# A change to a kernel

A Trainium2 kernel in raw Bass. Each change is traced through the code before it is run; then its result is given, and at the end why.

## The inputs

From the reference program:

~~~python
D_MODEL = 1024
BATCH = 1
SEQ = 1024
DEPTH = 2
DEC_BATCH = 8
DEC_SEQ = 1
PAST_LEN = 4096
PAGE_SIZE = 128
N_A_LAYERS = DEPTH // 2
N_B_LAYERS = DEPTH - N_A_LAYERS
HEAD_DIM = 64
A_GROUPS = ((128, 1), (512, 4), (2048, 16))
N_GROUPS = len(A_GROUPS)
A_HEADS = D_MODEL // (2 * HEAD_DIM)
B_HEADS = D_MODEL // HEAD_DIM
B_KV_HEADS = 2
B_WINDOW = 128
D_FF = 2816
CONV_W = 3
ROPE_THETA = 10000.0
EPS = 1e-6
BLOCK = 128
kernel_name = "yoco_dilated_swa_sink_convffn_step"
_drawn_inputs = setup_inputs
def setup_inputs(seed: int = 0) -> dict:
    key = jax.random.key(seed)
    ks = iter(jax.random.split(key, 40))
    def nrm(shape, scale):
        return scale * jax.random.normal(next(ks), shape, jnp.float32)
    def gain(shape):
        return 1.0 + 0.05 * jax.random.normal(next(ks), shape, jnp.float32)
    def a_cache(window):
        return nrm((N_A_LAYERS, DEC_BATCH, 2, min(window, PAST_LEN), A_HEADS, HEAD_DIM), 1.0)
    tap_bias = (jnp.arange(CONV_W) == CONV_W - 1).astype(jnp.float32)[None, :, None]
    return {
        "x_prompt": nrm((BATCH, SEQ, D_MODEL), 1.0),
        "x_sample": nrm((DEC_BATCH, DEC_SEQ, D_MODEL), 1.0),
        "cache_a_kv_w128": a_cache(A_GROUPS[0][0]),
        "cache_a_kv_w512": a_cache(A_GROUPS[1][0]),
        "cache_a_kv_w2048": a_cache(A_GROUPS[2][0]),
        "cache_b_kv": nrm((DEC_BATCH, 2, min(B_WINDOW, PAST_LEN), B_KV_HEADS, HEAD_DIM), 1.0),
        "state_ffn_conv": nrm((DEPTH, DEC_BATCH, CONV_W - 1, 2 * D_FF), 1.0),
        "attn_norm_g": gain((DEPTH, D_MODEL)),
        "ffn_norm_g": gain((DEPTH, D_MODEL)),
        "a_w_in": nrm((N_A_LAYERS, D_MODEL, 3 * N_GROUPS * A_HEADS * HEAD_DIM), D_MODEL ** -0.5),
        "a_q_norm_g": gain((N_A_LAYERS, N_GROUPS, HEAD_DIM)),
        "a_k_norm_g": gain((N_A_LAYERS, N_GROUPS, HEAD_DIM)),
        "a_w_out": nrm((N_A_LAYERS, A_HEADS * HEAD_DIM, D_MODEL), (A_HEADS * HEAD_DIM) ** -0.5),
        "b_kv_norm_g": gain((D_MODEL,)),
        "b_w_kv": nrm((D_MODEL, 2 * B_KV_HEADS * HEAD_DIM), D_MODEL ** -0.5),
        "b_k_norm_g": gain((HEAD_DIM,)),
        "b_w_q": nrm((N_B_LAYERS, D_MODEL, B_HEADS * HEAD_DIM), D_MODEL ** -0.5),
        "b_q_norm_g": gain((N_B_LAYERS, HEAD_DIM)),
        "b_sinks": nrm((N_B_LAYERS, B_HEADS), 1.0),
        "b_w_out": nrm((N_B_LAYERS, B_HEADS * HEAD_DIM, D_MODEL), (B_HEADS * HEAD_DIM) ** -0.5),
        "ffn_w_up": nrm((DEPTH, D_MODEL, 2 * D_FF), D_MODEL ** -0.5),
        "ffn_conv_w": nrm((DEPTH, CONV_W, 2 * D_FF), 0.3) + tap_bias,
        "ffn_conv_b": nrm((DEPTH, 2 * D_FF), 0.02),
        "ffn_w_down": nrm((DEPTH, D_FF, D_MODEL), D_FF ** -0.5),
    }
def setup_inputs(seed=0):
    import zlib
    import numpy as np
    out = dict(_drawn_inputs(seed))
    spreads = {}
    factors = {'a_q_norm_g': 7.068, 'b_q_norm_g': 8.0, 'b_sinks': 7.785}
    for name, (base, spread) in spreads.items():
        noise = np.random.default_rng([zlib.crc32(name.encode()), seed]).standard_normal(out[name].shape)
        drawn = base * np.exp(spread * noise) if base else spread * noise
        out[name] = __import__('jax').numpy.asarray(drawn.astype(out[name].dtype))
    for name, factor in factors.items():
        out[name] = (out[name] * factor).astype(out[name].dtype)
    return out
~~~

## The kernel

This version passes the check below. Parts that the changes do not touch are left out, as marked.

~~~python
from contextlib import ExitStack
import numpy as np
import concourse.bass as bass
from concourse import mybir
F32 = mybir.dt.float32
F32R = mybir.dt.float32r
BF16 = mybir.dt.bfloat16
ALU = mybir.AluOpType
ACT = mybir.ActivationFunctionType
AX_X = mybir.AxisListType.X
P = 128
D = 1024
KC = D // P
SEQ = 1024
NS = 8
# ... lines 16 to 22 left out
GROUPS = ((128, 1), (512, 4), (2048, 16))
NG = len(GROUPS)
A_PAIRS = 4
B_CHUNKS = 8
EPS = 1e-6
SCALE = HD ** -0.5
# ... lines 29 to 56 left out
        half = m % HD < HD // 2
# ... lines 58 to 82 left out
def build(nc, a, outs):
    with ExitStack() as ctx:
# ... lines 85 to 106 left out
        cw = sb("cw", [P, 2, 4, 2 * FC])
        st_T = sb("st_T", [P, 2, NS, 4 * FC])
# ... lines 109 to 115 stand in the diff
        ident = cst[:, C_ID:C_ID + P]
        ones = cst[:, C_ONES:C_ONES + P]
        blk, rot = head_ops[:, 0, :], head_ops[:, 1, :]
        def carve(*sizes):
            at, views = 0, []
            for s in sizes:
                views.append(arena[:, at:at + s])
                at += s
            assert at <= ARENA, at
            return views
        scratch = nc.dram_tensor("scratch", [46, P, T], F32).ap()
        stats = nc.dram_tensor("stats", [2, NG, 32, P], F32).ap()
# ... lines 128 to 184 left out
        class Dilated:
            def __init__(self):
# ... lines 187 to 197 left out
                self.out_dve = sem("a_out_dve")
                self.pv = sem("a_pv")
                self.o_act = sem("a_o_act")
                self.o_dve = sem("a_o_dve")
                self.k_out = [sem(f"a_k_out{i}") for i in range(2)]
                self.v_out = [sem(f"a_v_out{i}") for i in range(2)]
                self.st_out = sem("a_st_out")
                self.st_in = sem("a_st_in")
                self.w_step = sem("a_w_step")
                self.w_exp = sem("a_w_exp")
# ... lines 208 to 211 left out
        DA = Dilated()
# ... lines 213 to 256 left out
        ZA, ZB = Sample("sa", 4), Sample("sb", 2)
# ... lines 258 to 262 left out
        def load(sp, src, u0, m=0, i=0):
            slot, u, _ = unit_at(u0, m, i)
# ... lines 265 to 275 left out
        def split_lo(pool, u0, m=0, i=0):
            slot, u, _ = unit_at(u0, m, i)
# ... lines 278 to 506 left out
        def proj_main(pe, c, k, u0, m, i, t):
            slot, u, _ = unit_at(u0, m, i)
# ... lines 509 to 526 left out
        def proj_evac(act, c, k, u0, m, i, t, gain):
            _, u, _ = unit_at(u0, m, i)
# ... lines 529 to 700 left out
        def out_main(pe, n, banks, u0, half, kcs, parts, done):
            slot, u, _ = unit_at(u0)
# ... lines 703 to 804 left out
        def up_pe(pe, unit, k):
            slot, u, _ = unit_at(*unit)
# ... lines 807 to 906 left out
        def conv_dve(v, l, n, which, ch, s, products):
# ... lines 908 to 913 left out
            v.tensor_scalar(c[:, 0:T], u[:, 2:U1], w[2], w[3], ALU.mult, ALU.add).then_inc(conv_step, 1)
# ... lines 915 to 918 left out
            v.scalar_tensor_tensor(cs, state[1], w[1], cs, ALU.mult, ALU.add).then_inc(conv_step, 1)
# ... lines 920 to 923 left out
            v.scalar_tensor_tensor(cs, state[0], w[0], cs, ALU.mult, ALU.add).then_inc(conv_out, 1)
        def gated_dve(v, z, e):
# ... lines 926 to 928 left out
            v.tensor_tensor(fbuf, cv, ebuf, ALU.mult).then_inc(f_raw, 1)
            v.wait_ge(fhi_ready, z.f + e + 1)
            v.tensor_tensor(f_lo[:, e, :], fbuf, f_hi[:, e, :].bitcast(F32), ALU.subtract).then_inc(flo_ready, 1)
# ... lines 932 to 993 left out
        def tails_sp(sp, l):
# ... lines 995 to 997 left out
            for s in range(NS):
                r = 2 * FC * (s % 2)
                sp.dma_start(outs["ffn_conv_sample"][l, s, 1].rearrange("(c f) -> c f", f=P),
# ... lines 1001 to 1008 stand in the diff
        s_qh, s_ql = [x[0:NS, 4:6, :].rearrange("p k t -> p (k t)")[:, 0:NG * CROW] for x in (xh, xl)]
        s_sel = xh[0:NS, 6, 0:NS * P].rearrange("p (s n) -> p s n", n=P)
        s_cols = u_tail[:, 3:10, :].rearrange("p a c -> p (a c)")[:, 0:36 * NS].rearrange("p (c s) -> p c s", s=NS)
# ... lines 1012 to 1018 stand in the diff
        a_s, a_pt, a_vt, a_mix, a_st, a_e, a_min, a_stat = carve(
            3 * 1024, 5 * T - 3 * 1024, 2 * 8 * 192, SEQ, 6 * P, 3 * P, P, 2 * 96)
# ... lines 1021 to 1024 left out
        a_st = a_st[0:16, :].rearrange("p (g w n) -> p g w n", g=NG, w=2)
        a_e = a_e[0:16, :].rearrange("p (g n) -> p g n", g=NG)
        a_min = a_min[0:16, :]
        a_turn = u_tail[0:96, 0:3, :].rearrange("p a c -> p (a c)")[:, 0:P]
        a_og = [rope[:, 0, 0:SEQ], rope[:, 1, 0:SEQ], rinv[:, 0:SEQ]]
        k_stage = [w_raw[:, 1, 0:512], w_raw[:, 1, 512:1024]]
        assert U_AOUT % RING == 0
        def first_a(x):
            return 10 * (x // NG) + A_FIRST[x % NG]
        def last_a(x):
            return first_a(x) + A_LEN[x % NG] - 1
        def group_a(u):
# ... lines 1037 to 1042 stand in the diff
            x, v = group_a(u)
            g = x % NG
            if g == 0:
# ... lines 1046 to 1060 left out
        def masked_to(u):
            return sum(2 * len(tiles_a(n)) for n in range(u + 1))
        def jobs_at(k):
# ... lines 1064 to 1076 stand in the diff
                names += [("t", k - 2, 0), ("t", k - 2, 1)]
            return names
        ON_ACT = {"v": False, "k": False, "stat": True, "w": False, "sq": False}
        order_a, job_a, evacs_a = [], {}, [0, 0]
        for step in range(A_STEPS):
            for name in jobs_at(step):
                on_act = name[2] == 0 if name[0] == "t" else ON_ACT[name[0]]
# ... lines 1084 to 1089 stand in the diff
        A_TAIL = 43
        def wait_emptied(eng, name):
            _, on_act, count = job_a[name]
            eng.wait_ge(DA.out_act if on_act else DA.out_dve, count)
        def wait_bank_a(pe, name):
            n = job_a[name][0]
            if n >= 2:
                wait_emptied(pe, order_a[n - 2])
            else:
                pe.wait_ge(acc_evac, 3 * CH_B)
        def wait_job(eng, name):
            eng.wait_ge(DA.job, job_a[name][0] + 1)
# ... lines 1102 to 1161 left out
                sp.wait_ge(DA.kq_lo, 2 * (x - 2) + 1)
            sp.dma_start(raw_a(x, "k"), rows_in_scratch(1, x)).then_inc(DA.k_in[(x + 1) % 2], 16)
# ... lines 1164 to 1173 stand in the diff
                    if k == (first_a(x - 1) + 2 if x > 1 else -3):
                        if x > 1:
# ... lines 1176 to 1179 left out
                if k == 30:
                    sp.dma_start(s_cols, scratch[0:A_CHUNKS, :, SEQ:T].rearrange("c p t -> p c t")).then_inc(ZA.cols, 16)
                for x in starting(k - 2):
                    i, g = divmod(x, NG)
                    wait_emptied(sp, ("v", x, 1))
                    for t in range(NTILE):
                        heads = a_vt[:, x % 2, t, :].rearrange("p (a d) -> p a d", d=HD)[:, 0:3:2, :]
                        to = outs_g[g][0, 0, 1].rearrange("t (j h) d -> t j h d", h=2)[:, i]
                        if g == 0 and t == NTILE - 1:
                            sp.dma_start(to, heads).then_inc(DA.v_out[x % 2], 16)
                        elif g == 1 and t % 2:
                            sp.dma_start(to.rearrange("(n r) h d -> r n h d", r=4)[t // 2], heads) \
                                .then_inc(DA.v_out[x % 2], 16)
# ... lines 1193 to 1209 stand in the diff
                    to = stats[i % 2]
                    sp.dma_start(to[0], a_turn[0:32, :]).then_inc(DA.st_out, 16)
                    for q in range(4):
                        sp.dma_start(to[1].rearrange("a (x r n) -> r a x n", x=2, r=4)[q]
                                     .rearrange("(a y) x n -> a (y x) n", y=4),
                                     a_turn[32 + q:64:4, :].rearrange("p (x n) -> p x n", x=8)).then_inc(DA.st_out, 16)
                    for q in range(4):
                        sp.dma_start(to[2, 8 * q:8 * q + 8].rearrange("b (s n) -> s b n", s=8),
                                     a_turn[64 + 8 * q:72 + 8 * q, :].rearrange("p (b n) -> p b n", b=8)) \
# ... lines 1219 to 1225 stand in the diff
                if k in (39, 40, 41):
                    wait_job(sp, ("t", k - 2, 1))
# ... lines 1228 to 1252 left out
        def key_rows_pe(pe, n):
            _, g, t0, cnt = K_JOBS[n % 4]
            x = NG * (n // 4) + g
            landed_a(pe, x, "k")
            wait_bank_a(pe, ("k", n))
            for e in range(cnt):
                mm = pe.transpose(bank_a(("k", n))[:, P * e:P * e + P],
                                  raw_a(x, "k")[:, P * (t0 + e):P * (t0 + e) + P], ident)
            mm.then_inc(DA.job, 1)
        def stats_pe(pe, i):
            pe.wait_ge(DA.exped, masked_to(10 * i + 9))
            pe.wait_ge(DA.masked, masked_to(10 * i + 9))
# ... lines 1265 to 1271 stand in the diff
                    mm = pe.matmul(bank_a(("w", i, g, half))[:, P * e:P * e + P].rearrange("p (n s) -> p s n", s=8),
                                   sel[:, 4 * half + e, :], a_e[:, g, :], start=True, stop=True)
                mm.then_inc(DA.job, 1)
        def turn_a_pe(pe, u, e):
            wait_bank_a(pe, ("t", u, e))
            pe.wait_ge(DA.exped, masked_to(u - 1) + (e + 1) * len(tiles_a(u)))
            for h in range(2):
                for b, _, _ in turns_a(u, e):
                    mm = pe.transpose(bank_a(("t", u, e))[:, 2 * P * h + P * b:2 * P * h + P * b + P],
# ... lines 1281 to 1290 left out
        def values_a_pe(pe, u):
            x, v = group_a(u)
            g = x % NG
            for e in range(2):
# ... lines 1295 to 1312 left out
                mm.then_inc(DA.pv, 1)
        def sample_rows_pe(pe, g):
            pe.wait_ge(ZA.cols, 16)
            wait_bank_a(pe, ("sq", g))
            for e in range(4):
                mm = pe.transpose(bank_a(("sq", g))[0:NS, P * e:P * e + P], s_cols[:, 4 * g + e, :], ident)
            mm.then_inc(DA.job, 1)
        def sample_rows_dve(v_, g):
            q = slice(CROW * g, CROW * g + CROW)
            wait_job(v_, ("sq", g))
            if g == 0:
                v_.wait_ge(DA.scored, last_a(A_GRP - 2) + 1)
            v_.tensor_copy(s_qh[:, q], bank_a(("sq", g))[0:NS, :]).then_inc(ZA.kt, 1)
            v_.wait_ge(ZA.kt, g + 1)
            v_.tensor_tensor(s_ql[:, q], bank_a(("sq", g))[0:NS, :], s_qh[:, q].bitcast(F32), ALU.subtract) \
                .then_inc(DA.out_dve, 1)
        def attn_a_pe(pe, k0, k1):
# ... lines 1330 to 1343 stand in the diff
                    scores_a_pe(pe, k + 1)
                if 0 <= k - 2 < A_UNITS:
                    turn_a_pe(pe, k - 2, 0)
                    turn_a_pe(pe, k - 2, 1)
                if 0 <= k - 3 < A_UNITS:
# ... lines 1349 to 1352 left out
        def mask_a_dve(v_, u, e):
# ... lines 1354 to 1364 left out
            for _, t, _, _, c, w in tiles[per * e:per * e + per]:
                m0 = 4 * P if g == 2 else 2 * P * g + 2 * P - w
                mask = masks[:, m0:m0 + w]
                for h in range(2):
                    v_.tensor_tensor_reduce(a_s[:, u % 3, h, c:c + w], acc[:, 2 * (u % 2) + h, c:c + w], mask,
                                            scale=-SCALE, scalar=top[:], op0=ALU.add, op1=ALU.min,
                                            accum_out=stat_col(i, g, 0, h, t)).then_inc(DA.masked, 1)
        def value_rows_dve(v_, x):
            for half in range(2):
                wait_job(v_, ("v", x, half))
                if x >= 2:
                    v_.wait_ge(DA.pv, 2 * (last_a(x - 2) + 1))
                    v_.wait_ge(DA.v_out[x % 2], 16 * sum((1, 4, 8)[y % NG] for y in range(x % 2, x, 2)))
                v_.tensor_copy(a_vt[:, x % 2, 4 * half:4 * half + 4, :]
                               .rearrange("p t (a b) -> p t a b", b=HD)[:, :, 0:3:2, :],
                               bank_a(("v", x, half)).rearrange("p (t a b) -> p t a b", t=4, a=2)) \
                    .then_inc(DA.out_dve, 1)
        def o_evac(eng, copy, x, half, done):
# ... lines 1383 to 1390 left out
            else:
                if i and g:
                    eng.wait_ge(DA.mixed, 4 * i - 2)
                copy(a_og[g][:, HALF * half:HALF * half + HALF], aux[:, half, :]).then_inc(done, 1)
        def probs_a(eng, copy, u, e, done):
# ... lines 1396 to 1399 left out
            if u >= 2:
                eng.wait_ge(DA.pv, 2 * (u - 2) + e + 1)
            b0 = turns_a(u, e)[0][0]
# ... lines 1403 to 1434 stand in the diff
                wait_job(v_, ("w", i, g, half))
                v_.wait_ge(DA.o_act, NG * i + g + 1)
                v_.wait_ge(DA.o_dve, NG * i + g + 1)
                if g == 0:
                    v_.wait_ge(DA.o_lo, 2 * i)
                v_.tensor_tensor(a_og[g][:, cols] if g else a_mix[:, cols], a_og[g][:, cols],
                                 bank_a(("w", i, g, half)), ALU.mult).then_inc(DA.out_dve, 1)
# ... lines 1442 to 1452 stand in the diff
                    if k == last_a(x) + 4:
                        v_.wait_ge(DA.pv, 2 * (last_a(x) + 1))
                        o_evac(v_, v_.tensor_copy, x, 1, DA.o_dve)
                if k < A_UNITS:
                    mask_a_dve(v_, k, 0)
                if k == 0:
# ... lines 1459 to 1480 stand in the diff
            if x >= NG:
                act.wait_ge(DA.scored, last_a(x - NG) + 1)
            elif x:
                act.wait_ge(w_used, U_AOUT)
            for to, of in zip(views_a(x, what, hi, True), views_a(x, what, raw_a(x, what), False)):
                ins = act.copy(to, of)
            ins.then_inc(DA.kq_hi, 1)
        def split_a_lo(pool, x, what):
            hi, lo = rows_a(x, what)
            pool.wait_ge(DA.kq_hi, 2 * x + (what == "q") + 1)
            for to, of, h in zip(views_a(x, what, lo, True), views_a(x, what, raw_a(x, what), False),
                                 views_a(x, what, hi, True)):
                ins = pool.tensor_tensor(to, of, h.bitcast(F32), ALU.subtract)
            ins.then_inc(DA.kq_lo, 1)
        def exps_a_act(act, u, e):
# ... lines 1496 to 1499 left out
            for n in range(per * e, per * e + per):
                _, t, _, _, c, w = tiles[n]
                for h in range(2):
                    act.wait_ge(DA.masked, masked_to(u - 1) + 2 * n + h + 1)
                    y = a_s[:, u % 3, h, c:c + w]
                    act.activation(y, y, ACT.Exp, bias=stat_col(i, g, 0, h, t), scale=-1.0,
                                   accum_out=stat_col(i, g, 1, h, t)).then_inc(DA.exped, 1)
        def stats_act(act, i):
# ... lines 1508 to 1510 left out
            act.copy(a_turn, bank_a(("stat", i))[0:96, 0:P]).then_inc(DA.out_act, 1)
        def mixed_act(act, i, half):
            cols = slice(HALF * half, HALF * half + HALF)
# ... lines 1514 to 1522 stand in the diff
                    exps_a_act(act, k, 0)
# ... lines 1524 to 1562 stand in the diff
                        pool.tensor_tensor(xl[:, i, cols], a_mix[:, cols], xh[:, i, cols].bitcast(F32),
                                           ALU.subtract).then_inc(DA.o_lo, 1)
        b_vt, b_s, b_pt, b_vrow = carve(2 * 8 * 192, 16 * 260, 4 * 512, SEQ)
# ... lines 1566 to 1568 left out
        b_negm, b_den, b_rec = [x.rearrange("p (v e h) -> p v e h", v=4, e=2)
                                for x in carve(10 * T + 10 * NS + 256, 16, 16, 16)[1:]]
# ... lines 1571 to 1575 left out
        def attn_b_sp(sp):
            sp.wait_ge(w_used, U_BQ + B_CHUNKS)
            kv_rows = scratch[A_CHUNKS:A_CHUNKS + 2]
            def keys(kv):
                for h in range(2):
                    sp.dma_start(f_lo[HD * h:HD * h + HD, kv, 0:SEQ].bitcast(F32),
                                 kv_rows[0, HD * kv:HD * kv + HD, 0:SEQ]).then_inc(WB.k_in[kv], 16)
# ... lines 1583 to 1587 left out
            sp.dma_start(b_vrow, kv_rows[1, :, 0:SEQ]).then_inc(WB.v_in, 16)
# ... lines 1589 to 1592 left out
            for c in range(B_CHUNKS):
                sp.wait_ge(WB.pv, 8 * c + 1)
# ... lines 1595 to 1606 left out
        def split_b_lo(v, n):
            hi, lo = kq_split(*split_order()[n])
            v.wait_ge(WB.kq_hi, n + 1)
            v.tensor_tensor(lo, lo.bitcast(F32), hi.bitcast(F32), ALU.subtract).then_inc(WB.kq_lo, 1)
# ... lines 1611 to 1616 left out
        def scores_b_pe(pe, u):
            c, v, kv = unit_b(u)
            if v == 0:
                pe.wait_ge(WB.kq_lo, split_order().index(("q", c)) + 1)
# ... lines 1621 to 1624 left out
            for e in range(2):
                t = 2 * v + e
                cols = key_cols(t)
# ... lines 1628 to 1649 left out
        def values_b_pe(pe, u):
            c, v, kv = unit_b(u)
            for e in range(2):
                t = 2 * v + e
                wait_probs_out(pe, u, e)
                if t % 4 == 0 and c:
                    pe.wait_ge(WB.o_lo, 2 * c + t // 4 - 1)
# ... lines 1657 to 1679 left out
        def mask_b_dve(v_, u):
# ... lines 1681 to 1686 left out
            for e in range(2):
                t = 2 * v + e
                cols = key_cols(t)
                v_.wait_ge(WB.scored, 2 * u + 2)
                for h in range(2):
                    mask = masks[:, 5 * P + cols.start:5 * P + cols.stop]
                    v_.tensor_tensor_reduce(b_s[:, v, e, h, cols],
                                            acc[:, 2 * (u % 2) + h, 2 * P * e + cols.start:2 * P * e + 2 * P], mask,
                                            scale=-SCALE, scalar=neg_sink[:, 2 * c + h:2 * c + h + 1],
                                            op0=ALU.add, op1=ALU.min, accum_out=b_negm[:, v, e, h:h + 1]) \
                        .then_inc(WB.masked, 1)
        def attn_b_dve(v_):
# ... lines 1699 to 1710 left out
            for k in range(UNITS_B + 5):
# ... lines 1712 to 1720 left out
                if 0 <= k - 4 < UNITS_B and (k - 4) % 2:
                    c, b = divmod((k - 4) // 2, 2)
                    v_.wait_ge(WB.o_hi, 2 * c + b + 1)
                    v_.tensor_tensor(xl[:, c, 512 * b:512 * b + 512], aux[:, b, :],
                                     xh[:, c, 512 * b:512 * b + 512].bitcast(F32), ALU.subtract).then_inc(WB.o_lo, 1)
                if 0 <= k - 2 < UNITS_B and k % 2:
                    probs_out(v_, v_.tensor_copy, k - 2, 1, WB.pt_second_dve)
        def scale_b(eng, u, e, h, done):
            x = b_s[:, u % 4, e, h, key_cols(2 * (u % 4) + e)]
            eng.tensor_scalar(x, x, b_rec[:, u % 4, e, h:h + 1], None, ALU.mult).then_inc(done, 1)
# ... lines 1731 to 1735 left out
        def probs_out(eng, copy, u, e, done):
            t = 2 * (u % 4) + e
            eng.wait_ge(WB.turned, 2 * u + e + 1)
            if u >= 2:
                eng.wait_ge(WB.pv, 2 * u + e - 3)
            cols = key_cols(t)
            to, of = [x.rearrange("p (h c) -> p h c", h=2)[:, :, cols] for x in
                      (b_pt[:, 2 * (u % 2) + e, :], acc[:, 4 + e, :])]
            copy(to, of).then_inc(done, 1)
        def attn_b_act(act):
            split_b_act(act, 0)
            split_b_act(act, 1)
            for k in range(UNITS_B + 5):
                if 0 <= k - 4 < UNITS_B and (k - 4) % 2:
                    c, b = divmod((k - 4) // 2, 2)
                    act.wait_ge(WB.pv, 8 * c + 4 * b + 4)
# ... lines 1752 to 1776 left out
        def cache_rows_sp(sp, n):
# ... lines 1778 to 1781 left out
            elif m >= 0:
                sp.wait_ge(ZA.pe, m - STEPS_A + 1)
            src = caches[g][0, 2 * s2:2 * s2 + 2, w].rearrange("s (n d) h e -> n d s (h e)", d=GROUPS[g][1])
            sp.dma_start(s_ring[n % RS], src[:, 0]).then_inc(ZA.cache[n % RS], 16)
        def sample_a_sp(sp):
            sp.wait_ge(DA.pv, 2 * A_UNITS)
            cache_rows_sp(sp, 3)
            for x in range(2):
                sp.wait_ge(DA.k_out[x], 16 * 2 * A_PAIRS)
                sp.wait_ge(DA.v_out[x], 16 * 13 * A_PAIRS // 2)
            for n in (2, 3, 4):
                load(sp, wcols(w_aout, n % 4, 2 * P), U_AOUT + n)
            sp.wait_ge(DA.o_lo, 2 * A_PAIRS)
# ... lines 1795 to 1799 left out
            for w2 in range(2):
                for g2 in range(NG):
                    sp.dma_start(out_caches[g2][0, :, w2, GROUPS[g2][0] - 1].rearrange("s h d -> s (h d)"),
                                 s_kvn[0:NS, CROW * (3 * w2 + g2):CROW * (3 * w2 + g2) + CROW]).then_inc(ZA.out, 16)
        def spread_pe(pe, n):
# ... lines 1805 to 1807 left out
            else:
                pe.wait_ge(DA.masked, masked_to(A_UNITS - 1))
                wait_emptied(pe, ("sq", NG - 1))
                pe.wait_ge(ZA.prep, 1)
# ... lines 1812 to 1814 left out
                                   x[:, CROW * g:CROW * g + CROW], start=x is s_qh, stop=x is s_ql)
            mm.then_inc(ZA.spread, 1)
# ... lines 1817 to 1823 stand in the diff
            for g in range(NG):
                for h in range(2):
# ... lines 1826 to 1831 stand in the diff
                if 0 <= n - FIRST < PIECES // 2:
                    aout_first_pe(pe, n - FIRST)
                b = n - (STEPS_A - 2 * NG)
                if b >= 0:
                    if b:
                        pe.wait_ge(ZA.kept, b)
                    for e in range(4):
                        mm = pe.transpose(aux[0:NS, 0, P * e:P * e + P], s_cols[:, 12 + 4 * b + e, :], ident)
                    mm.then_inc(ZA.moved, 1)
            pe.wait_ge(ZA.summed, STEPS_A)
# ... lines 1842 to 1865 left out
            for g in range(NG):
                for c in range(4):
                    mm = pe.matmul(acc[:, 3, 16 * c:16 * c + 16].rearrange("p (s h) -> p s h", h=2),
                                   s_kvn[0:NS, CROW * (3 + g) + P * c:CROW * (3 + g) + P * c + P],
                                   s_D[0:NS, 64 * g:64 * g + 64].rearrange("p (h c s) -> p c s h", h=2, c=4)[:, c],
                                   start=False, stop=True, skip_group_check=True)
            mm.then_inc(ZA.pe, 1)
        def head_sums(v, n):
            g, s2 = divmod(n, NS // 2)
            to = s_stc.rearrange("p (g h c s) -> p g s c h", g=NG, h=2, s=NS)
            v.wait_ge(ZA.multiplied, n + 1)
            for e in range(2):
                ins = v.tensor_reduce(to[:, g, 2 * s2 + e], s_mul[n % 2][:, 512 * e:512 * e + 512]
                                      .rearrange("p (c h d) -> p c h d", h=2, d=HD), AX_X, ALU.add)
            ins.then_inc(ZA.summed, 1)
# ... lines 1881 to 1893 stand in the diff
                    v.wait_ge(ZA.summed, n - 1)
                v.tensor_tensor(s_mul[n % 2].rearrange("p (a n) -> p a n", a=2), s_ring[n % RS],
                                acc[:, 2 * n % 4:2 * n % 4 + 2, :], ALU.mult).then_inc(ZA.multiplied, 1)
                if n:
# ... lines 1898 to 1903 stand in the diff
            v.tensor_copy(s_all[0:64, 384:387], aux[0:64, 1, 0:NG]).then_inc(ZA.step, 1)
            v.wait_ge(ZA.step, 2)
            v.tensor_reduce(s_red[0:64, 0:1], s_all[0:64, :], AX_X, ALU.max).then_inc(ZA.step, 1)
            v.wait_ge(ZA.step, 3)
            v.tensor_scalar(s_red[0:64, 1:2], s_red[0:64, 0:1], -SCALE, None, ALU.mult).then_inc(ZA.step, 1)
            v.wait_ge(ZA.act, 1)
            v.reciprocal(s_red[0:64, 3:4], s_red[0:64, 2:3]).then_inc(ZA.step, 1)
            v.wait_ge(ZA.step, 5)
            v.tensor_scalar(s_all[0:64, :], s_all[0:64, :], s_red[0:64, 3:4], None, ALU.mult).then_inc(ZA.step, 1)
# ... lines 1913 to 1919 left out
            v.tensor_copy(s_pT, acc[:, 1, 0:192]).then_inc(ZA.step, 1)
            v.tensor_copy(s_D[0:NS, :], acc[0:NS, 2, 0:192]).then_inc(ZA.step, 1)
            for n in range(PIECES // 2, PIECES):
                aout_first_dve(v, n)
            v.wait_ge(ZA.pe, STEPS_A + 1)
# ... lines 1925 to 1930 left out
            v.tensor_tensor(xl[:, 0:4, SEQ:T], s_of.rearrange("p (c s) -> p c s", s=NS),
                            xh[:, 0:4, SEQ:T].bitcast(F32), ALU.subtract).then_inc(ZA.fin, 1)
        def sample_a_act(act):
            split_ahead(act, U_AOUT)
            act.wait_ge(DA.o_lo, 2 * A_PAIRS)
            for b in range(2 * NG):
# ... lines 1937 to 1939 left out
                act.copy(s_kvn[0:NS, CROW * b:CROW * b + CROW], aux[0:NS, 0, :]).then_inc(ZA.kept, 1)
            split_ahead(act, U_AOUT + 2)
            act.wait_ge(ZA.step, 4)
            act.activation(s_all[0:64, :], s_all[0:64, :], ACT.Exp, bias=s_red[0:64, 1:2], scale=SCALE,
                           accum_out=s_red[0:64, 2:3]).then_inc(ZA.act, 1)
            act.wait_ge(ZA.step, 12)
            act.copy(xh[:, 0:4, SEQ:T], s_of.rearrange("p (c s) -> p c s", s=NS)).then_inc(ZA.act, 1)
# ... lines 1947 to 1954 left out
        def sample_b_sp(sp):
            sp.dma_start(b_cols, scratch[A_CHUNKS:46, :, SEQ:T].rearrange("c p t -> p c t")).then_inc(ZB.cols, 16)
            sp.dma_start(b_new.rearrange("p (c t) -> p c t", c=2),
                         scratch[A_CHUNKS:A_CHUNKS + 2, :, SEQ - P:SEQ].rearrange("c p t -> p c t")) \
                .then_inc(ZB.cols, 16)
# ... lines 1960 to 1968 left out
        def sample_b_pe(pe):
            pe.wait_ge(WB.o_lo, 2 * B_CHUNKS)
            pe.wait_ge(ZB.cols, 32)
# ... lines 1972 to 1981 left out
            pe.wait_ge(ZB.prep, 6)
# ... lines 1983 to 2091 left out
        def _(sp):
# ... lines 2093 to 2126 left out
        def _(pool):
# ... lines 2128 to 2147 left out
        def _(act):
# ... lines 2149 to 2169 left out
        def _(v):
# ... lines 2171 to 2193 left out
        def _(pe):
# ... lines 2195 to 2239 left out
~~~

## The check

Each version is built for the chip and then run in the instruction-level simulator with its race detector on. The run must end, and the outputs must be finite and agree with the reference within bounds. A version can fail by a data race, a semaphore race, a deadlock, NaN or inf, wrong values, a read of memory that it has not written, or a refusal by the build. The simulator fills memory that was never written with NaN and refuses most reads of bytes that still belong to an earlier tile.

## Change 1, to the kernel above

~~~diff
--- before.py
+++ after.py
@@ -109,7 +109,7 @@
         u_tail = sb("u_tail", [P, 10, 2 * FC])
         neg_sink = sb("neg_sink", [P, 2 * B_CHUNKS])
         sink_col = sb("sink_col", [P, 1])
-        ARENA = 10800
+        ARENA = 10824
         arena = sb("arena", [P, ARENA])
         acc = ctx.enter_context(nc.psum_tensor("acc", [P, 6, 512], F32))
         aux = ctx.enter_context(nc.psum_tensor("aux", [P, 2, 512], F32))
@@ -1001,8 +1001,9 @@
                              tail_sb[r:r + 2 * FC, P * (1 + s // 2):P * (2 + s // 2)]).then_inc(tail_out, 16)
         CROW = A_PAIRS * P
         STEPS_A = NG * NS // 2
-        s_r0, s_r1, s_r2, s_r3, s_r4, s_r5, s_all, s_pT, s_dg, s_D, s_kvn, s_stc, s_prod, s_red, s_of = carve(
-            *[1024] * 6, 387, 192, 192, 192, 24 * P, 192, 96, 8, 32)
+        s_r0, s_r1, s_r2, s_r3, s_r4, s_r5, s_all, s_pT, s_dg, s_D, s_kvn, s_stc, s_red, s_of = carve(
+            *[1024] * 6, 387, 192, 192, 192, 24 * P, 192, 8, 32)
+        s_prod = arena[:, ARENA - 96:ARENA]
         s_ring, s_mul = [s_r1, s_r2, s_r0, s_r3], [s_r4, s_r5]
         RS = len(s_ring)
         s_ring = [x.rearrange("p (a n) -> p a n", a=2) for x in s_ring]
@@ -1012,7 +1013,7 @@
         A_UNITS = 10 * A_PAIRS
         A_GRP = NG * A_PAIRS
         A_FIRST, A_LEN = (0, 4, 8), (4, 4, 2)
-        K_JOBS = ((2, 0, 7, 1), (3, 1, 4, 4), (6, 2, 0, 4), (7, 2, 4, 4))
+        K_JOBS = ((-7, 0, 7, 1), (-2, 1, 4, 4), (2, 2, 0, 4), (4, 2, 4, 4))
         AHEAD = 5
         A_STEPS = A_UNITS + 10
         HALF = SEQ // 2
@@ -1037,6 +1038,13 @@
             i, r = divmod(u, 10)
             g = 0 if r < 4 else 1 if r < 8 else 2
             return NG * i + g, r - A_FIRST[g]
+        def split_at(x):
+            return first_a(x) - (7, 7, 8)[x % NG]
+        def splitting(k):
+            return [x for x in range(1, A_GRP) if split_at(x) == k]
+        def key_jobs_at(k):
+            return [4 * i + n for i in range(A_PAIRS) for n in range(4)
+                    if k == (10 * i + K_JOBS[n][0] if 10 * i + K_JOBS[n][0] > 0 else (2, 0)[n])]
         def starting(k):
             return [x for x in range(A_GRP) if first_a(x) == k]
         def tiles_a(u):
@@ -1064,13 +1072,11 @@
             names = []
             for x in starting(k - 1):
                 names += [("v", x, 0), ("v", x, 1)]
-            i, r = divmod(k, 10)
-            if 0 <= i < A_PAIRS:
-                names += [("k", 4 * i + n) for n in range(4) if K_JOBS[n][0] == r]
+            names += [("k", n) for n in key_jobs_at(k)]
             i, r = divmod(k - 10, 10)
             if 0 <= i < A_PAIRS:
                 names += [("stat", i)] if r == 1 else []
-                names += [("w", i, r - 5, half) for half in range(2)] if 5 <= r < 8 else []
+                names += [("w", i, r - 6, half) for half in range(2)] if 6 <= r < 9 else []
             if 38 <= k < 38 + NG:
                 names += [("sq", k - 38)]
             if 0 <= k - 2 < A_UNITS:
@@ -1084,6 +1090,7 @@
                 evacs_a[on_act] += 1
                 job_a[name] = (len(order_a), on_act, evacs_a[on_act])
                 order_a.append(name)
+        key_order = [name[1] for name in order_a if name[0] == "k"]
         def bank_a(name):
             n, _, _ = job_a[name]
             return acc[:, 4 + n % 2, :]
@@ -1164,10 +1171,10 @@
         def attn_a_sp(sp):
             outs_g = [outs["a_w128_prompt"], outs["a_w512_prompt"], outs["a_w2048_prompt"]]
             for k in range(-AHEAD, A_STEPS):
-                for x in starting(k + 5):
+                for x in splitting(k + 2):
                     if x > 1:
                         attn_a_loads(sp, x, "k")
-                for x in starting(k + 4):
+                for x in splitting(k + 1):
                     if x > 1:
                         attn_a_loads(sp, x, "q")
                 for x in range(1, A_GRP):
@@ -1193,17 +1200,15 @@
                         elif g == 2:
                             sp.dma_start(to.rearrange("(n s) h d -> s n h d", s=8)[t], heads) \
                                 .then_inc(DA.v_out[x % 2], 16)
-                i, r = divmod(k - 1, 10)
-                if 0 <= i < A_PAIRS:
-                    for n in range(4):
-                        step, g, t0, cnt = K_JOBS[n]
-                        if step == r:
-                            wait_emptied(sp, ("k", 4 * i + n))
-                            first = t0 - (SEQ - min(GROUPS[g][0], SEQ)) // P
-                            to = outs_g[g][0, 0, 0].rearrange("(t p) (j h) d -> p t j (h d)", p=P, j=A_PAIRS)
-                            sp.dma_start(to[:, first:first + cnt, i, :],
-                                         k_stage[n % 2][:, 0:P * cnt].rearrange("p (t c) -> p t c", c=P)) \
-                                .then_inc(DA.k_out[n % 2], 16)
+                for n in key_jobs_at(k - 1):
+                    i, (_, g, t0, cnt) = n // 4, K_JOBS[n % 4]
+                    stage = key_order.index(n) % 2
+                    wait_emptied(sp, ("k", n))
+                    first = t0 - (SEQ - min(GROUPS[g][0], SEQ)) // P
+                    to = outs_g[g][0, 0, 0].rearrange("(t p) (j h) d -> p t j (h d)", p=P, j=A_PAIRS)
+                    sp.dma_start(to[:, first:first + cnt, i, :],
+                                 k_stage[stage][:, 0:P * cnt].rearrange("p (t c) -> p t c", c=P)) \
+                        .then_inc(DA.k_out[stage], 16)
                 i, r = divmod(k - 10, 10)
                 if 0 <= i < A_PAIRS and r == 2:
                     wait_emptied(sp, ("stat", i))
@@ -1219,7 +1224,7 @@
                             .then_inc(DA.st_out, 16)
                     sp.wait_ge(DA.st_out, 16 * 9 * (i + 1))
                     if i:
-                        sp.wait_ge(DA.w_step, 8 * i)
+                        sp.wait_ge(DA.w_step, 7 * i)
                     sp.dma_start(a_st, to.rearrange("g (w p) n -> p g w n", w=2)).then_inc(DA.st_in, 16)
                 if k >= 0 and k % 10 == 5 and k // 10 < A_PAIRS:
                     copy_piece(sp, 0, k // 10)
@@ -1265,7 +1270,7 @@
             wait_bank_a(pe, ("stat", i))
             pe.transpose(bank_a(("stat", i))[0:96, 0:P], a_stat[:, i % 2, :], ident).then_inc(DA.job, 1)
         def weights_pe(pe, i, g):
-            pe.wait_ge(DA.w_step, 8 * (i + 1))
+            pe.wait_ge(DA.w_step, 7 * (i + 1))
             for half in range(2):
                 wait_bank_a(pe, ("w", i, g, half))
                 for e in range(4):
@@ -1330,14 +1335,13 @@
             for k in range(k0, k1):
                 for x in starting(k - 1):
                     value_rows_pe(pe, x)
-                i, r = divmod(k, 10)
-                if 0 <= i < A_PAIRS and r in (2, 3, 6, 7):
-                    key_rows_pe(pe, 4 * i + (2, 3, 6, 7).index(r))
+                for n in key_jobs_at(k):
+                    key_rows_pe(pe, n)
                 i, r = divmod(k - 10, 10)
                 if 0 <= i < A_PAIRS and r == 1:
                     stats_pe(pe, i)
-                if 0 <= i < A_PAIRS and 5 <= r < 8:
-                    weights_pe(pe, i, r - 5)
+                if 0 <= i < A_PAIRS and 6 <= r < 9:
+                    weights_pe(pe, i, r - 6)
                 if 38 <= k < 38 + NG:
                     sample_rows_pe(pe, k - 38)
                 if 0 <= k + 1 < A_UNITS:
@@ -1403,32 +1407,36 @@
             to, of = [y.rearrange("p (h c) -> p h c", h=2)[:, :, P * b0:] for y in
                       (a_pt[:, 2 * (u % 2) + e, :], bank_a(("t", u, e)))]
             copy(to, of).then_inc(done, 1)
-        def shares_dve(v_, i):
-            v_.wait_ge(DA.st_in, 16 * (i + 1))
+        def shares_pool(pool, i):
+            pool.wait_ge(DA.st_in, 16 * (i + 1))
             if i:
-                wait_job(v_, ("w", i - 1, 2, 1))
-            n, s = a_st[:, :, 0, :], 8 * i
-            v_.tensor_tensor(a_min, n[:, 0], n[:, 1], ALU.min).then_inc(DA.w_step, 1)
-            v_.wait_ge(DA.w_step, s + 1)
-            v_.tensor_tensor(a_min, a_min, n[:, 2], ALU.min).then_inc(DA.w_step, 1)
-            v_.wait_ge(DA.w_step, s + 2)
-            v_.tensor_tensor(a_e, n, a_min.unsqueeze(1).to_broadcast([16, NG, P]), ALU.subtract) \
+                wait_job(pool, ("w", i - 1, 2, 1))
+            n, s = a_st[:, :, 0, :], 7 * i
+            pool.tensor_tensor(a_min, n[:, 0], n[:, 1], ALU.min).then_inc(DA.w_step, 1)
+            pool.wait_ge(DA.w_step, s + 1)
+            pool.tensor_tensor(a_min, a_min, n[:, 2], ALU.min).then_inc(DA.w_step, 1)
+            pool.wait_ge(DA.w_step, s + 2)
+            pool.tensor_tensor(a_e, n, a_min.unsqueeze(1).to_broadcast([16, NG, P]), ALU.subtract) \
                 .then_inc(DA.w_step, 1)
         def shares_act(act, i):
-            act.wait_ge(DA.w_step, 8 * i + 3)
+            act.wait_ge(DA.w_step, 7 * i + 3)
             act.activation(a_e, a_e, ACT.Exp, scale=-1.0).then_inc(DA.w_exp, 1)
-        def weights_dve(v_, i):
-            d, s = a_st[:, :, 1, :], 8 * i + 3
-            v_.wait_ge(DA.w_exp, i + 1)
-            v_.tensor_tensor(d, d, a_e, ALU.mult).then_inc(DA.w_step, 1)
-            v_.wait_ge(DA.w_step, s + 1)
-            v_.tensor_tensor(a_min, d[:, 0], d[:, 1], ALU.add).then_inc(DA.w_step, 1)
-            v_.wait_ge(DA.w_step, s + 2)
-            v_.tensor_tensor(a_min, a_min, d[:, 2], ALU.add).then_inc(DA.w_step, 1)
-            v_.wait_ge(DA.w_step, s + 3)
-            v_.reciprocal(a_min, a_min).then_inc(DA.w_step, 1)
-            v_.wait_ge(DA.w_step, s + 4)
-            v_.tensor_tensor(a_e, a_e, a_min.unsqueeze(1).to_broadcast([16, NG, P]), ALU.mult).then_inc(DA.w_step, 1)
+        def sums_pool(pool, i):
+            d, s = a_st[:, :, 1, :], 7 * i + 3
+            pool.wait_ge(DA.w_exp, 3 * i + 1)
+            pool.tensor_tensor(d, d, a_e, ALU.mult).then_inc(DA.w_step, 1)
+            pool.wait_ge(DA.w_step, s + 1)
+            pool.tensor_tensor(a_min, d[:, 0], d[:, 1], ALU.add).then_inc(DA.w_step, 1)
+            pool.wait_ge(DA.w_step, s + 2)
+            pool.tensor_tensor(a_min, a_min, d[:, 2], ALU.add).then_inc(DA.w_step, 1)
+        def sums_act(act, i):
+            act.wait_ge(DA.w_step, 7 * i + 6)
+            act.activation(a_min, a_min, ACT.Ln).then_inc(DA.w_exp, 1)
+            act.wait_ge(DA.w_exp, 3 * i + 2)
+            act.activation(a_min, a_min, ACT.Exp, scale=-1.0).then_inc(DA.w_exp, 1)
+        def weights_pool(pool, i):
+            pool.wait_ge(DA.w_exp, 3 * i + 3)
+            pool.tensor_tensor(a_e, a_e, a_min.unsqueeze(1).to_broadcast([16, NG, P]), ALU.mult).then_inc(DA.w_step, 1)
         def weigh_dve(v_, i, g):
             for half in range(2):
                 cols = slice(HALF * half, HALF * half + HALF)
@@ -1442,11 +1450,12 @@
         def key_rows_dve(v_, n):
             cnt = K_JOBS[n % 4][3]
             wait_job(v_, ("k", n))
-            if n < 2:
+            turn, stage = divmod(key_order.index(n), 2)
+            if turn:
+                v_.wait_ge(DA.k_out[stage], 16 * turn)
+            else:
                 v_.wait_ge(lo_ready, U_AOUT + 2)
-            else:
-                v_.wait_ge(DA.k_out[n % 2], 16 * (n // 2))
-            v_.tensor_copy(k_stage[n % 2][:, 0:P * cnt], bank_a(("k", n))[:, 0:P * cnt]).then_inc(DA.out_dve, 1)
+            v_.tensor_copy(k_stage[stage][:, 0:P * cnt], bank_a(("k", n))[:, 0:P * cnt]).then_inc(DA.out_dve, 1)
         def attn_a_dve(v_, k0, k1):
             for k in range(k0, k1):
                 for x in range(A_GRP):
@@ -1459,22 +1468,17 @@
                     v_.memset(a_vt[:, :, :, HD:2 * HD].rearrange("p b t c -> p (b t) c"), 0.0).then_inc(DA.cleared, 1)
                 for x in starting(k - 1):
                     value_rows_dve(v_, x)
-                i, r = divmod(k, 10)
-                if 0 <= i < A_PAIRS and r in (2, 3, 6, 7):
-                    key_rows_dve(v_, 4 * i + (2, 3, 6, 7).index(r))
+                for n in key_jobs_at(k):
+                    key_rows_dve(v_, n)
                 i, r = divmod(k - 10, 10)
-                if 0 <= i < A_PAIRS and 5 <= r < 8:
-                    weigh_dve(v_, i, r - 5)
+                if 0 <= i < A_PAIRS and 6 <= r < 9:
+                    weigh_dve(v_, i, r - 6)
                 if 38 <= k < 38 + NG:
                     sample_rows_dve(v_, k - 38)
                 if k < A_UNITS:
                     mask_a_dve(v_, k, 1)
                 if 0 <= k - 2 < A_UNITS:
                     probs_a(v_, v_.tensor_copy, k - 2, 1, DA.out_dve)
-                if 0 <= i < A_PAIRS and r == 3:
-                    shares_dve(v_, i)
-                if 0 <= i < A_PAIRS and r == 4:
-                    weights_dve(v_, i)
         def split_a_act(act, x, what):
             hi, _ = rows_a(x, what)
             landed_a(act, x, what)
@@ -1514,9 +1518,9 @@
             act.wait_ge(DA.mixed, 4 * i + 2 + half + 1)
             act.copy(xh[:, i, cols], a_mix[:, cols]).then_inc(DA.o_hi, 1)
         def attn_a_act(act):
-            for k in range(-3, A_STEPS):
+            for k in range(-AHEAD, A_STEPS):
                 for x in range(A_GRP):
-                    if k == last_a(x) + (2, 4, 3)[x % NG]:
+                    if k == last_a(x) + (4, 4, 3)[x % NG]:
                         act.wait_ge(DA.pv, 2 * (last_a(x) + 1 - (2, 0, 1)[x % NG]))
                         o_evac(act, act.copy, x, 0, DA.o_act)
                 if 0 <= k < A_UNITS:
@@ -1524,39 +1528,43 @@
                 i, r = divmod(k - 10, 10)
                 if 0 <= i < A_PAIRS and r == 1:
                     stats_act(act, i)
+                if 0 <= i < A_PAIRS and r == 4:
+                    sums_act(act, i)
                 if 0 <= k - 2 < A_UNITS:
                     probs_a(act, act.copy, k - 2, 0, DA.out_act)
                 if 0 <= k < A_UNITS:
                     exps_a_act(act, k, 1)
-                for x in starting(k + 3):
-                    if x:
-                        split_a_act(act, x, "k")
-                for x in starting(k + 2):
-                    if x:
-                        split_a_act(act, x, "q")
                 if 0 <= i < A_PAIRS and r == 3:
                     shares_act(act, i)
-                if 0 <= i < A_PAIRS and r == 8:
+                for x in splitting(k):
+                    split_a_act(act, x, "k")
+                for x in splitting(k - 1):
+                    split_a_act(act, x, "q")
+                if 0 <= i < A_PAIRS and r == 9:
                     mixed_act(act, i, 0)
                     mixed_act(act, i, 1)
         def attn_a_pool(pool):
-            for k in range(-3, A_STEPS):
-                for x in starting(k + 3):
-                    if x:
-                        split_a_lo(pool, x, "k")
-                for x in starting(k + 2):
-                    if x:
-                        split_a_lo(pool, x, "q")
+            for k in range(-AHEAD, A_STEPS):
                 i, r = divmod(k - 10, 10)
-                if 0 <= i < A_PAIRS and r in (6, 7):
+                if 0 <= i < A_PAIRS and r == 3:
+                    shares_pool(pool, i)
+                if 0 <= i < A_PAIRS and r == 4:
+                    sums_pool(pool, i)
+                if 0 <= i < A_PAIRS and r == 5:
+                    weights_pool(pool, i)
+                for x in splitting(k):
+                    split_a_lo(pool, x, "k")
+                for x in splitting(k - 1):
+                    split_a_lo(pool, x, "q")
+                if 0 <= i < A_PAIRS and r in (7, 8):
                     for half in range(2):
                         cols = slice(HALF * half, HALF * half + HALF)
-                        wait_emptied(pool, ("w", i, r - 5, half))
-                        if r == 7:
+                        wait_emptied(pool, ("w", i, r - 6, half))
+                        if r == 8:
                             pool.wait_ge(DA.mixed, 4 * i + half + 1)
-                        pool.tensor_tensor(a_mix[:, cols], a_mix[:, cols], a_og[r - 5][:, cols], ALU.add) \
+                        pool.tensor_tensor(a_mix[:, cols], a_mix[:, cols], a_og[r - 6][:, cols], ALU.add) \
                             .then_inc(DA.mixed, 1)
-                if 0 <= i < A_PAIRS and r == 8:
+                if 0 <= i < A_PAIRS and r == 9:
                     for half in range(2):
                         cols = slice(HALF * half, HALF * half + HALF)
                         pool.wait_ge(DA.o_hi, 2 * i + half + 1)
@@ -1817,7 +1825,6 @@
         def sample_first_pe(pe):
             spread_pe(pe, 0)
             spread_pe(pe, 1)
-        def sample_a_pe(pe):
             pe.wait_ge(DA.o_act, A_GRP)
             pe.wait_ge(DA.o_dve, A_GRP)
             pe.wait_ge(ZA.prep, 2)
@@ -1826,6 +1833,7 @@
                     pe.matmul(aux[32 * h:32 * h + 32, 1, g:g + 1],
                               s_prod[HD * h:HD * h + HD, 32 * g:32 * g + 32], ones[HD * h:HD * h + HD, 0:1],
                               start=True, stop=True)
+        def sample_a_pe(pe):
             for n in range(STEPS_A):
                 if n >= 2:
                     spread_pe(pe, n)
@@ -1881,13 +1889,14 @@
         def sample_first_dve(v):
             v.wait_ge(DA.scored, A_UNITS)
             v.tensor_copy(s_sel, ident[0:NS, 0:NS].unsqueeze(2).to_broadcast([NS, NS, P])).then_inc(ZA.prep, 1)
-        def sample_a_dve(v):
-            v.wait_ge(DA.o_lo, 2 * A_PAIRS)
+            v.tensor_tensor(s_prod.rearrange("p (c s) -> p c s", s=NS), s_cols[:, 0:12, :], s_cols[:, 12:24, :],
+                            ALU.mult).then_inc(ZA.prep, 1)
+            v.wait_ge(DA.pv, 2 * A_UNITS)
             for x in range(2):
                 v.wait_ge(DA.v_out[x], 16 * 13 * A_PAIRS // 2)
-            v.tensor_tensor(s_prod.rearrange("p (c s) -> p c s", s=NS), s_cols[:, 0:12, :], s_cols[:, 12:24, :],
-                            ALU.mult).then_inc(ZA.prep, 1)
-            for n in range(STEPS_A):
+            sample_steps_dve(v, 0, 2)
+        def sample_steps_dve(v, n0, n1):
+            for n in range(n0, n1):
                 v.wait_ge(ZA.cache[n % RS], 16 * (n // RS + 1))
                 v.wait_ge(ZA.spread, n + 1)
                 if n >= 2:
@@ -1898,6 +1907,9 @@
                     head_sums(v, n - 1)
                 if 0 <= n - 1 - FIRST < PIECES // 2:
                     aout_first_dve(v, n - 1 - FIRST)
+        def sample_a_dve(v):
+            sample_steps_dve(v, 2, STEPS_A)
+            v.wait_ge(DA.o_lo, 2 * A_PAIRS)
             head_sums(v, STEPS_A - 1)
             v.wait_ge(ZA.moved, 7)
             v.tensor_copy(s_all[0:64, 0:384], acc[0:64, 0, 0:384]).then_inc(ZA.step, 1)
~~~

### Trace

1. The diff, hunk by hunk.
- `ARENA` goes from 10800 to 10824. `s_prod` leaves the sample carve and becomes the last 96 columns.
- `K_JOBS` steps change. `split_at`, `splitting`, `key_jobs_at` and `key_order` are new.
- `jobs_at` takes the new key steps; the `w` jobs move from r 5..7 to 6..8.
- SP loads k and q by `splitting`, and key rows are stored by `key_order` stage.
- `w_step` goes from 8 to 7 per pair. Shares, sums and the last multiply move from Vector to Pool. The reciprocal becomes Ln and Exp on Scalar, with `w_exp` at 3 per pair.
- The Scalar evacuation of group 0 moves from +2 to +4, `mixed_act` to r 9, and the Pool mixes to 7, 8 and 9.
- The `s_prod` matmuls into `aux[.., 1, ..]` move into `sample_first_pe`.
- The `s_prod` multiply and sample steps 0 and 1 move into `sample_first_dve`. The `o_lo` wait moves behind all the steps.

2. Does the new `s_prod` lie on live bytes? T is SEQ + NS = 1032. The Dilated carve ends its views at: `a_s` 3072, `a_pt` 5160, `a_vt` 8232, `a_mix` 9256, `a_st` 10024, `a_e` 10408, `a_min` 10536, `a_stat` 10728. So `s_prod` at 10728..10824 is clear of them. The sample carve ends at 10411. The row growth is 96 bytes.

3. Key jobs. Order by hand: k=0 n1; k=2 n0, n2; k=3 n4; k=4 n3; k=8 n5; k=12 n6; k=13 n8; k=14 n7; last k=34 n15. PE, Vector and `jobs_at` all call `key_jobs_at`, so bank parity agrees. Each stage gets 8 stores, giving 128, which is what `DA.k_out[x], 16 * 2 * A_PAIRS` expects. Vector waits for `16 * turn`, meaning all earlier stores of that stage. Staging holds.

4. Loads against the raw key rows. Keys of x=3 load at SP k=1, after n1 at k=0; x=4 at k=5, after n3 at k=4; x=5 at k=8, after n4 at k=3. Keys of x=2 load at k=-2, while n0 of x=0 is read at k=2. The guard inside `attn_a_loads` is left out. If it waits for that job, PE can still reach k=2: through that point it needs only x=0 rows and Vector evacuations, and Scalar stalls at k=0 after its exps of unit 0. No cycle shows.

5. Splits. The x=3 split at k=3 waits for `scored` 4, and unit 3 is scored at PE k=2. x=4 at k=7 waits for 8, scored at k=6. x=5 at k=10 waits for 10, scored at k=8. `kq_hi` order stays monotone: k at -3, 0, 3, 7, 10, with q one step later.

6. The weight chain. Pool shares give `w_step` 7i+3, sums 7i+6, and the multiply 7i+7. `sums_act` waits for 7i+6, and PE waits for `7 * (i + 1)`. `w_exp` passes 3i+1, 3i+2 and 3i+3. Scalar k=13 runs `shares_act` before its split, and Pool runs `shares_pool` before `split_a_lo`, so neither blocks the other. At k=14 `sums_act` waits only for Pool's sums, which need `w_exp` from k=13. The next pair's first write of `a_min` follows `st_in`, whose DMA follows `w_step` 7i. The operands are SBUF only, which the Trainium skill allows for GpSimd. The Ln input includes a term of at least 1 for the winning group. The chain closes.

7. Mixing. For pair i-1, `weigh_dve` g=0 runs at 10i+6 and Scalar evacuates the next group 0 at 10i+7; that is why the offset became +4. PE first needs that `aux` half at values step 10i+7, and the evacuation stands first in Scalar's step. The printed 4i-2 guards `a_og[1]`; the branch for `a_og[2]`, with its own wait, is left out. Vector also waits for `pv` of unit 10i+9, which follows Scalar's probs at 10i+11, issued after `mixed_act` at 10i+9 waited for 4i. The order exists.

8. The early PE work. `sample_first_pe` waits for `o_act` and `o_dve` at 12. The last Vector evacuation is at k = 39+4 = 43. If the call stands at `A_TAIL = 43`, PE waits there, while Vector needs only spreads 0 and 1, already issued, and `pv` 80, issued by PE k=42. Vector then reaches k=43. No deadlock. `s_cols` is ordered for Vector through the `sq` jobs, whose PE side waited for `ZA.cols`.

9. Early Vector steps 0 and 1: the multiply outputs. `s_mul` is `s_r4`, `s_r5`, columns 4096..6144, over `a_pt` and `a_vt`. Waits `DA.pv, 2 * A_UNITS` and both `DA.v_out` at 416 end every use of those. Ring slots 0 and 1 are columns 1024..3072, over `a_s`, filled at SP k=39 and 40 behind the printed `wait_job`. This part is closed.

10. Step 1 also writes something else: `if n:` leads to `head_sums(v, n - 1)`, so `sample_steps_dve(v, 0, 2)` runs `head_sums(v, 0)`. It writes `s_stc`. Sample carve: 6144, `s_all` 6531, `s_pT` 6723, `s_dg` 6915, `s_D` 7107, `s_kvn` 10179, `s_stc` 10371. `a_e` is 10024..10408 on partitions 0..15. All of `s_stc` lies inside that column range. `head_sums` writes every partition at offsets g·64 + h·32 + c·8 + s, here 0, 1, 8, 9 and so on: columns 10179, 10180, 10187.

11. Is `a_e` dead by then? For pair 3, `shares_pool` writes it at k=43, `shares_act` rewrites it, `weights_pool` writes it at k=45, and `weights_pe` reads it at k=46..48. Vector's waits before `head_sums(v, 0)` are `scored`, `pv`, `v_out`, `cache`, `spread` and `multiplied`. None carries `w_step` 28, `w_exp` 12 or the last `w` job. Formerly `DA.o_lo, 2 * A_PAIRS` stood before every step and ended those uses. Pool's side waits only for `st_in` and the previous `w` job, so it does not order itself after `head_sums` either.

12. Does the call come before the tail? The call lines are left out. `A_TAIL = 43`, the `k0, k1` arguments of `attn_a_dve` and `attn_a_pe`, and the `scored` wait at the head of `sample_first_dve` point to steps 43..49 being issued after it. With the call after step 49, Vector would already have waited for the last `w` job and the overlap would be ordered.

13. Forecast: the chains in steps 3 to 9 show no failure in printed lines. The `s_stc` write against Pool and Scalar uses of `a_e` has no ordering with the tail split. The race detector should report that before damaged weights reach a comparison. What remains open is the call position and the `attn_a_loads` guard.

Verdict before the run: it fails with a data race (chance of passing: 10 in 100).

### Result

The version was refused by the build.

~~~text
AssertionError: tensor_tensor on nc.gpsimd: min with in0 dt.float32, in1 dt.float32 and out dt.float32 has no Pool-engine datapath: with a floating-point out the Pool engine runs only pow, or add, subtract and mult on floating-point inputs (neuron-cc: NCC_IBIR766 "the Pool engine only supports pow/add/subtract/mult for float TensorTensor", or NCC_IXCG966 / NCC_IXCG083 when in0 is a 32- or 64-bit integer); use nc.vector.tensor_tensor
  line 2138, in build: @block.gpsimd
  line 2147, in _: attn_a_pool(pool)
  line 1550, in attn_a_pool: shares_pool(pool, i)
  line 1415, in shares_pool: pool.tensor_tensor(a_min, n[:, 0], n[:, 1], ALU.min).then_inc(DA.w_step, 1)
~~~

## Trying a fix

The build refuses `pool.tensor_tensor(a_min, n[:, 0], n[:, 1], ALU.min)`: on float32, Pool's `tensor_tensor` runs only pow, add, subtract and mult. The change moved this line from Vector to Pool, and trace step 6 checked only the memory. The second `ALU.min` has the same fault; the other moved `tensor_tensor` calls are subtract, mult and add. A repair needs both minima on Vector at r 3, with Pool's subtract waiting for `w_step` 7i+2. Vector also keeps the `st_in` and `w` job waits. Steps 10 and 11 bear on this: if the sample call precedes step 43, likely, pair 3's `a_e` would now be written after `head_sums(v, 0)` and overwrite its sums. So `s_stc` goes before `s_kvn`, to 7107..7299, inside the finished `a_vt`.

~~~diff
--- before.py
+++ after.py
@@ -1002,6 +1002,6 @@
         CROW = A_PAIRS * P
         STEPS_A = NG * NS // 2
-        s_r0, s_r1, s_r2, s_r3, s_r4, s_r5, s_all, s_pT, s_dg, s_D, s_kvn, s_stc, s_red, s_of = carve(
-            *[1024] * 6, 387, 192, 192, 192, 24 * P, 192, 8, 32)
+        s_r0, s_r1, s_r2, s_r3, s_r4, s_r5, s_all, s_pT, s_dg, s_D, s_stc, s_kvn, s_red, s_of = carve(
+            *[1024] * 6, 387, 192, 192, 192, 192, 24 * P, 8, 32)
         s_prod = arena[:, ARENA - 96:ARENA]
         s_ring, s_mul = [s_r1, s_r2, s_r0, s_r3], [s_r4, s_r5]
@@ -1408,13 +1408,15 @@
                       (a_pt[:, 2 * (u % 2) + e, :], bank_a(("t", u, e)))]
             copy(to, of).then_inc(done, 1)
+        def shares_dve(v_, i):
+            v_.wait_ge(DA.st_in, 16 * (i + 1))
+            if i:
+                wait_job(v_, ("w", i - 1, 2, 1))
+            n, s = a_st[:, :, 0, :], 7 * i
+            v_.tensor_tensor(a_min, n[:, 0], n[:, 1], ALU.min).then_inc(DA.w_step, 1)
+            v_.wait_ge(DA.w_step, s + 1)
+            v_.tensor_tensor(a_min, a_min, n[:, 2], ALU.min).then_inc(DA.w_step, 1)
         def shares_pool(pool, i):
-            pool.wait_ge(DA.st_in, 16 * (i + 1))
-            if i:
-                wait_job(pool, ("w", i - 1, 2, 1))
-            n, s = a_st[:, :, 0, :], 7 * i
-            pool.tensor_tensor(a_min, n[:, 0], n[:, 1], ALU.min).then_inc(DA.w_step, 1)
-            pool.wait_ge(DA.w_step, s + 1)
-            pool.tensor_tensor(a_min, a_min, n[:, 2], ALU.min).then_inc(DA.w_step, 1)
-            pool.wait_ge(DA.w_step, s + 2)
+            n = a_st[:, :, 0, :]
+            pool.wait_ge(DA.w_step, 7 * i + 2)
             pool.tensor_tensor(a_e, n, a_min.unsqueeze(1).to_broadcast([16, NG, P]), ALU.subtract) \
                 .then_inc(DA.w_step, 1)
@@ -1480,4 +1482,6 @@
                 if 0 <= k - 2 < A_UNITS:
                     probs_a(v_, v_.tensor_copy, k - 2, 1, DA.out_dve)
+                if 0 <= i < A_PAIRS and r == 3:
+                    shares_dve(v_, i)
         def split_a_act(act, x, what):
             hi, _ = rows_a(x, what)
~~~

No float minimum is left on Pool. `w_step` still counts seven per pair: two from Vector, five from Pool. Vector's minima follow its mask and probability work of the step, so Scalar and Pool can wait for them without a cycle. The carve still ends at 10411, and `s_kvn` is written only after `o_lo`. The risks are left-out call positions, the guard in `attn_a_loads`, and faults that the refused build hid. A pass is more likely than not. Chance of passing: 64 in 100.

The patched version passed the check.

The run confirms that moving both minima to Vector clears the refusal, and the patched version passes in the simulator; it was not run on a chip. The patch cures the fault and gives up a part of the change, the two minima on Pool. The new place of `s_stc` rests on a guess at where the left-out sample call stands, and no run tested it alone.

## Why change 1 failed

The deciding rule comes from the build's message: the operations that Pool's `tensor_tensor` may run depend on the dtype, and a float32 minimum is not among them. Before the change Vector issued both minima in `shares_dve`, the engine to which the message points, so the build had nothing to refuse.

On a chip. The build refuses this version, so no program exists and nothing reaches a chip.

The trace in hindsight. Step 6 went wrong in its conclusion, "The chain closes." Its sentence "The operands are SBUF only, which the Trainium skill allows for GpSimd." holds, but it tests only the memory; the step then assumed that every ALU operation carries over from Vector to Pool. Set against the rule in the message, the list of moved operations (min, min, subtract, mult, add, add, mult) singles out min.

Step 4 also says that through k=2 PE "needs only x=0 rows": `key_rows_pe(pe, 1)` at k=0 reads the raw keys of x=1. The key loads that `attn_a_sp` prints start at x=2, so those of x=1 stand in left-out lines, likely ahead of them. The patched version keeps this order and its run ended, so this slip adds no cycle.

Step 13 is wrong that the chains in steps 3 to 9 "show no failure in printed lines": the refused line stands in the diff. Steps 10 to 13 put an ordering fault first, although a refusal by the build comes before any race. That second fault was never run by itself. Its columns recount as step 10 has them, but it needs the early Vector call to stand before the tail steps, so it is likely only. In the patched version `s_stc` shares no column with `a_e`: it lies within `a_vt`, whose uses end by `DA.pv` and `DA.v_out`.

To carry over. When a change moves arithmetic from the Vector engine to Pool, check each instruction's ALU operation together with its dtypes, as well as its memory: a float32 `tensor_tensor` there runs only pow, add, subtract and mult, so `min`, like any other operation, is refused.
